# A change to a kernel

A Trainium2 kernel in Tile for eight cores. Each change is traced through the code before it is run; then its result is given, and at the end why.

## The inputs

From the reference program:

~~~python
D_MODEL = 1024
BATCH = 1
SEQ = 2048
DEPTH = 1
RET_WIDTH = D_MODEL // 2
RET_HEADS = 4
RET_HEAD_DIM = RET_WIDTH // RET_HEADS
CONV_WIDTH = D_MODEL - RET_WIDTH
CONV_GROUPS = 8
CONV_K = 3
MIX_WIDTH = RET_WIDTH + CONV_WIDTH
IN_COLS = 4 * RET_WIDTH + 3 * CONV_WIDTH
CHUNK = 128
ROPE_BASE = 10000.0
N_GROUPS = 8
EXPERTS_PER_GROUP = 8
N_EXPERTS = N_GROUPS * EXPERTS_PER_GROUP
TOP_K = 2
EXPERT_FF = D_MODEL // 2
MOE_BLOCK = 128
EPS = 1e-6
kernel_name = "hybrid_retention_shortconv_hiermoe"
_drawn_inputs = setup_float32
def setup_float32(seed: int = 0) -> dict:
    key = jax.random.key(0)
    ks = jax.random.split(key, 16)
    f32 = jnp.float32
    nrm = lambda k, shape, scale: jax.random.normal(k, shape, f32) * scale
    return {
        "x": nrm(ks[0], (BATCH, SEQ, D_MODEL), 1.0),
        "norm1_w": 1.0 + nrm(ks[1], (DEPTH, D_MODEL), 0.02),
        "w_in": nrm(ks[2], (DEPTH, D_MODEL, IN_COLS), D_MODEL ** -0.5),
        "ret_gn_w": 1.0 + nrm(ks[3], (DEPTH, RET_WIDTH), 0.02),
        "conv_w": nrm(ks[4], (DEPTH, CONV_K, CONV_WIDTH), CONV_K ** -0.5),
        "w_o": nrm(ks[5], (DEPTH, MIX_WIDTH, D_MODEL), MIX_WIDTH ** -0.5),
        "norm2_w": 1.0 + nrm(ks[6], (DEPTH, D_MODEL), 0.02),
        "router_g_w": nrm(ks[7], (DEPTH, D_MODEL, N_GROUPS), D_MODEL ** -0.5),
        "router_g_b": nrm(ks[8], (DEPTH, N_GROUPS), 0.01),
        "router_e_w": nrm(ks[9], (DEPTH, N_GROUPS, D_MODEL, EXPERTS_PER_GROUP), D_MODEL ** -0.5),
        "router_e_b": nrm(ks[10], (DEPTH, N_GROUPS, EXPERTS_PER_GROUP), 0.01),
        "w_gate": nrm(ks[11], (DEPTH, N_EXPERTS, D_MODEL, EXPERT_FF), D_MODEL ** -0.5),
        "w_up": nrm(ks[12], (DEPTH, N_EXPERTS, D_MODEL, EXPERT_FF), D_MODEL ** -0.5),
        "w_down": nrm(ks[13], (DEPTH, N_EXPERTS, EXPERT_FF, D_MODEL), EXPERT_FF ** -0.5),
        "final_norm_w": 1.0 + nrm(ks[14], (D_MODEL,), 0.02),
    }
def setup_float32(seed=0):
    import zlib
    import numpy as np
    out = dict(_drawn_inputs(seed))
    spreads = {}
    factors = {'ret_gn_w': 4.712,
     'norm2_w': 3.067,
     'router_g_b': 5.147,
     'router_e_b': 5.905,
     'final_norm_w': 2.873}
    for name, (base, spread) in spreads.items():
        noise = np.random.default_rng([zlib.crc32(name.encode()), seed]).standard_normal(out[name].shape)
        drawn = base * np.exp(spread * noise) if base else spread * noise
        out[name] = __import__('jax').numpy.asarray(drawn.astype(out[name].dtype))
    for name, factor in factors.items():
        out[name] = (out[name] * factor).astype(out[name].dtype)
    return out
def setup_inputs():
    return {k: jnp.asarray(v).astype(jnp.bfloat16) for k, v in setup_float32(0).items()}
~~~

## The kernel

This version passes the check below.

~~~python
import numpy as np
import concourse.bass as bass
import concourse.tile as tile
from concourse import mybir
from concourse.replica_groups import get_cc_xor_peer_info
F32 = mybir.dt.float32
BF16 = mybir.dt.bfloat16
F16 = mybir.dt.float16
I32 = mybir.dt.int32
U32 = mybir.dt.uint32
ALU = mybir.AluOpType
ACT = mybir.ActivationFunctionType
AX = mybir.AxisListType
GROUPS = [list(range(8))]
P = 128
D = 1024
EPS = 1e-6
PC = 64
RING1 = 10
RING2 = 6
NSLOT = 8 * PC
def input_shard_spec():
    ax = ("core_a", "core_b", "hbm")
    return {
        "w_gate": (None, ax, None, None),
        "w_up": (None, ax, None, None),
        "w_down": (None, ax, None, None),
    }
def _tables():
    f = np.float32
    half = 64
    inv = (f(10000.0) ** (-np.arange(half, dtype=f) / f(half))).astype(f)
    ang = np.arange(2048, dtype=f)[:, None] * inv[None, :]
    cos, sin = np.cos(ang.astype(np.float64)), np.sin(ang.astype(np.float64))
    rope = np.concatenate([cos, cos, -sin, sin], axis=1).astype(f)
    lg = np.log1p(-(2.0 ** (-5.0 - np.arange(4))))
    i = np.arange(P)
    qdec = np.exp(lg[None, :] * (i[:, None] + 1)) * (P ** -0.5)
    kdec = np.exp(-lg[None, :] * (i[:, None] + 1))
    ident = np.eye(P)
    tri = (i[None, :] >= i[:, None]).astype(f)
    tris = (i[None, :] > i[:, None]).astype(f)
    rowid = i[:, None] + P * np.arange(5)[None, :] + 1
    io8 = np.tile(np.arange(8)[None, :], (P, 1))
    cst = np.concatenate([ident, tri, qdec, kdec, rowid, io8, io8 + 1], axis=1).astype(f)
    cstb = np.concatenate([ident, tris], axis=1).astype(mybir.dt.np(BF16))
    csth = np.tile(np.arange(NSLOT)[None, :], (P, 1)).astype(np.float16)
    coef = np.zeros((8, 33))
    for r in range(8):
        for j in range(r):
            coef[r, j * 4:(j + 1) * 4] = np.exp(lg * 256 * (r - 1 - j))
        coef[r, 32] = 0.0 if r == 0 else 1.0
    coef = np.ascontiguousarray(np.tile(coef[:, None, :], (1, P, 1))).astype(f)
    cd = np.exp(lg * P)
    return rope, cst, cstb, csth, coef, cd
def kernel(tc, ins, outs):
    nc = tc.nc
    out = outs[0]
    rope_np, cst_np, cstb_np, csth_np, coef_np, cd = _tables()
    rope_d = nc.inline_tensor(rope_np, name="rope_tab")
    cst_d = nc.inline_tensor(cst_np, name="cst_tab")
    cstb_d = nc.inline_tensor(cstb_np, name="cstb_tab")
    csth_d = nc.inline_tensor(csth_np, name="csth_tab")
    coef_d = nc.inline_tensor(coef_np, name="coef_tab")
    send_d = nc.dram_tensor("moe_send", [NSLOT, D], BF16)
    recv_d = nc.dram_tensor("moe_recv", [NSLOT, D], BF16)
    acc_d = nc.dram_tensor("moe_acc", [NSLOT + P, D], BF16)
    back_d = nc.dram_tensor("moe_back", [NSLOT, D], BF16)
    x, w_in, w_o = ins["x"], ins["w_in"], ins["w_o"]
    wg_d, wu_d, wd_d = ins["w_gate"], ins["w_up"], ins["w_down"]
    pid = nc.partition_id()
    V, S, G, T = nc.vector, nc.scalar, nc.gpsimd, nc.tensor
    cpool = tc.sbuf_pool(name="const", bufs=1)
    cp = cpool.__enter__()
    wpool = tc.sbuf_pool(name="ring1", bufs=RING1)
    wp = wpool.__enter__()
    mpool = tc.sbuf_pool(name="mix", bufs=1)
    mp = mpool.__enter__()
    SYNC = mybir.DependencyInfo(mybir.DependencyClass.Sync, mybir.DependencyReason.DATA)
    ring = [wp]
    wdma = []
    def wload(view, chain=0):
        w = ring[0].tile([P, 4096], BF16, name="wt", tag="w")
        kk = view.shape[1]
        wv = w[:].rearrange("p (k n) -> p k n", k=kk)
        h = kk // 2
        for i in range(2):
            d = nc.sync.dma_start(out=wv[:, i * h:(i + 1) * h, :], in_=view[:, i * h:(i + 1) * h, :])
            if chain:
                tc.add_manual_dep(d.ins, wdma[-chain].ins.name, SYNC, reason="paced weight loads")
            wdma.append(d)
        return wv
    w_in_v = w_in[0].rearrange("(k p) n -> p k n", p=P)
    w_o_v = w_o[0].rearrange("(k p) n -> p k n", p=P)
    def load_win(j):
        return wload(w_in_v[:, :, j * 512:(j + 1) * 512])
    vecs = cp.tile([28, P], BF16, name="vecs")
    cstb = cp.tile([P, 256], BF16, name="cstb")
    nc.sync.dma_start(out=cstb[:], in_=cstb_d[:, :])
    nc.scalar.dma_start(out=vecs[0:8, :], in_=ins["norm1_w"][0, :].rearrange("(k p) -> k p", p=P))
    nc.scalar.dma_start(out=vecs[8:16, :], in_=ins["norm2_w"][0, :].rearrange("(k p) -> k p", p=P))
    nc.scalar.dma_start(out=vecs[16:28, :], in_=ins["conv_w"][0].rearrange("j (k p) -> (j k) p", p=P))
    x_sb = cp.tile([P, 2, D], BF16, name="x_sb")
    for t in range(2):
        nc.sync.dma_start(out=x_sb[:, t, :], in_=x[0, bass.ds(pid * 256 + t * P, P), :])
    xh = mp.tile([2, D], BF16, name="xh")
    nc.scalar.dma_start(out=xh[:], in_=x[0, bass.ds((pid * 256 + 2046) % 2048, 2), :])
    w_k = load_win(1)
    cst = cp.tile([P, cst_np.shape[1]], F32, name="cst")
    nc.scalar.dma_start(out=cst[:], in_=cst_d[:, :])
    coef = cp.tile([P, 33], F32, name="coef")
    nc.scalar.dma_start(out=coef[:], in_=coef_d[bass.ds(pid, 1), :, :].rearrange("a p c -> (a p) c"))
    rope = mp.tile([P, 2, 256], F32, name="rope")
    nc.scalar.dma_start(out=rope[:], in_=rope_d[bass.ds(pid * 256, 256), :].rearrange("(t p) d -> p t d", p=P))
    w_v = load_win(2)
    w_q = load_win(0)
    w_g = load_win(3)
    w_gc = load_win(5)
    w_u = load_win(6)
    w_gb = load_win(4)
    ident = cst[:, 0:128]
    tri = cst[:, 128:256]
    qdec = cst[:, 256:260]
    kdec = cst[:, 260:264]
    rowid = cst[:, 264:268]
    holeid = cst[:, 268:269]
    io8 = cst[:, 269:277]
    io8p1 = cst[:, 277:285]
    ident_b = cstb[:, 0:128]
    tris_b = cstb[:, 128:256]
    ones_b = cp.tile([P, P], BF16, name="ones_b")
    V.memset(ones_b[:], 1.0)
    mhalf = cp.tile([P, 8], F32, name="mhalf")
    G.memset(mhalf[:], -0.5)
    def late_loads():
        gnw = mp.tile([P, 512], BF16, name="gnw")
        nc.scalar.dma_start(out=gnw[:], in_=ins["ret_gn_w"][0, :].partition_broadcast(P))
        fnw = cp.tile([P, D], BF16, name="fnw")
        nc.scalar.dma_start(out=fnw[:], in_=ins["final_norm_w"][:].partition_broadcast(P))
        rbias = cp.tile([P, 72], BF16, name="rbias")
        nc.scalar.dma_start(out=rbias[:, 0:8], in_=ins["router_g_b"][0, :].partition_broadcast(P))
        nc.scalar.dma_start(out=rbias[:, 8:72], in_=ins["router_e_b"][0].rearrange("g e -> (g e)").partition_broadcast(P))
        rw_b = mp.tile([P, 8, 72], BF16, name="rw_b")
        nc.gpsimd.dma_start(out=rw_b[:, :, 0:8], in_=ins["router_g_w"][0].rearrange("(k p) g -> p k g", p=P))
        for g in range(8):
            nc.gpsimd.dma_start(out=rw_b[:, :, 8 + 8 * g:16 + 8 * g],
                                in_=ins["router_e_w"][0, g].rearrange("(k p) e -> p k e", p=P))
        csth = cp.tile([P, NSLOT], F16, name="csth")
        nc.scalar.dma_start(out=csth[:], in_=csth_d[:, :])
        zero = mp.tile([P, D], BF16, name="zero")
        G.memset(zero[:], 0.0)
        for c in range(5):
            if c < 4:
                nc.gpsimd.dma_start(out=send_d[c * P:(c + 1) * P, :], in_=zero[:])
            nc.gpsimd.dma_start(out=acc_d[c * P:(c + 1) * P, :], in_=zero[:])
        return gnw, fnw, rbias, rw_b, csth
    pA = tc.psum_pool(name="pA", bufs=2)
    psA = pA.__enter__()
    pB = tc.psum_pool(name="pB", bufs=2)
    psB = pB.__enter__()
    pC = tc.psum_pool(name="pC", bufs=2)
    psC = pC.__enter__()
    pMp = tc.psum_pool(name="pM", bufs=1)
    pM = pMp.__enter__()
    def rsqrt(o, i, n, np_=P):
        G.tensor_tensor(out=o, in0=i, in1=mhalf[0:np_, 0:n], op=ALU.pow)
    vps = psA.tile([P, 28], BF16, name="vps", tag="A")
    T.transpose(out=vps[:], in_=vecs[:], identity=ident_b[0:28, 0:28])
    vT = cp.tile([P, 28], F32, name="vT")
    V.tensor_copy(out=vT[:], in_=vps[:])
    xhi = mp.tile([P, 8, 258], BF16, name="xhi", tag="xhi")
    xlo = mp.tile([P, 8, 258], BF16, name="xlo", tag="xlo")
    for k in range(8):
        tp = (psA if k % 2 == 0 else psB).tile([P, 258], BF16, name="tp", tag="A" if k % 2 == 0 else "B")
        T.transpose(out=tp[:, 2:130], in_=x_sb[:, 0, k * P:(k + 1) * P], identity=ident_b)
        T.transpose(out=tp[:, 130:258], in_=x_sb[:, 1, k * P:(k + 1) * P], identity=ident_b)
        T.transpose(out=tp[:, 0:2], in_=xh[:, k * P:(k + 1) * P], identity=ident_b[0:2, 0:2])
        last_xhi = S.activation(out=xhi[:, k, :], in_=tp[:], func=ACT.Copy, scale=vT[:, k:k + 1])
        V.scalar_tensor_tensor(out=xlo[:, k, :], in0=tp[:], scalar=vT[:, k:k + 1], in1=xhi[:, k, :],
                               op0=ALU.mult, op1=ALU.subtract)
    rstd = cp.tile([P, 2], F32, name="rstd")
    rstdh = mp.tile([2, 1], F32, name="rstdh")
    junk = mp.tile([P, D], BF16, name="junk")
    ss = mp.tile([P, 3], F32, name="ss")
    with tc.issue_after(last_xhi.ins):
        for t in range(2):
            S.activation(out=junk[:], in_=x_sb[:, t, :], func=ACT.Square, accum_out=ss[:, t:t + 1])
        S.activation(out=junk[0:2, :], in_=xh[:], func=ACT.Square, accum_out=ss[0:2, 2:3])
    V.tensor_scalar(out=ss[:, 0:2], in0=ss[:, 0:2], scalar1=1.0 / D, scalar2=EPS, op0=ALU.mult, op1=ALU.add)
    V.tensor_scalar(out=ss[0:2, 2:3], in0=ss[0:2, 2:3], scalar1=1.0 / D, scalar2=EPS, op0=ALU.mult, op1=ALU.add)
    rsqrt(rstd[:], ss[:, 0:2], 2)
    rsqrt(rstdh[:], ss[0:2, 2:3], 1, 2)
    V.tensor_tensor(out=rstdh[:], in0=rstdh[:], in1=coef[0:2, 32:33], op=ALU.mult)
    def proj_tok(w, t):
        ps = psA.tile([P, 512], F32, name="pj", tag="A")
        for k in range(8):
            for s, src in enumerate((xhi, xlo)):
                T.matmul(out=ps[:], lhsT=src[:, k, 2 + t * P:2 + (t + 1) * P], rhs=w[:, k, :],
                         start=(k == 0 and s == 0), stop=(k == 7 and s == 1))
        return ps
    sk = mp.tile([P, 2, 4], F32, name="sk")
    sq = mp.tile([P, 2, 4], F32, name="sq")
    for t in range(2):
        V.tensor_scalar(out=sk[:, t, :], in0=kdec, scalar1=rstd[:, t:t + 1], scalar2=None, op0=ALU.mult)
        V.tensor_scalar(out=sq[:, t, :], in0=qdec, scalar1=rstd[:, t:t + 1], scalar2=None, op0=ALU.mult)
    rp = tc.sbuf_pool(name="ropet", bufs=1)
    rpp = rp.__enter__()
    order = {}
    def rope_evac(ps, sc, t, name):
        r = mp.tile([P, 4, P], F32, name=name, tag=name)
        a = rpp.tile([P, 4, P], F32, name="ra", tag="ra")
        V.tensor_tensor(out=a[:], in0=ps[:].rearrange("p (h d) -> p h d", h=4),
                        in1=sc[:, t, :].unsqueeze(2).to_broadcast([P, 4, P]), op=ALU.mult)
        b = rpp.tile([P, 4, P], F32, name="rb", tag="rb")
        V.tensor_tensor(out=b[:], in0=a[:], in1=rope[:, t, 0:128].unsqueeze(1).to_broadcast([P, 4, P]), op=ALU.mult)
        c = rpp.tile([P, 4, P], F32, name="rc", tag="rc")
        G.tensor_tensor(out=c[:, :, 0:64], in0=a[:, :, 64:128],
                        in1=rope[:, t, 128:192].unsqueeze(1).to_broadcast([P, 4, 64]), op=ALU.mult)
        order["pool"] = G.tensor_tensor(out=c[:, :, 64:128], in0=a[:, :, 0:64],
                        in1=rope[:, t, 192:256].unsqueeze(1).to_broadcast([P, 4, 64]), op=ALU.mult)
        order["dve"] = V.tensor_tensor(out=r[:], in0=b[:], in1=c[:], op=ALU.add)
        return r
    kr = [rope_evac(proj_tok(w_k, t), sk, t, f"kr{t}") for t in range(2)]
    with tc.issue_after(order["pool"].ins):
        gnw, fnw, rbias, rw_b, csth = late_loads()
    vv = []
    for t in range(2):
        ps = proj_tok(w_v, t)
        v_t = mp.tile([P, 4, P], F32, name=f"v{t}")
        S.activation(out=v_t[:], in_=ps[:].rearrange("p (h d) -> p h d", h=4), func=ACT.Copy, scale=rstd[:, t:t + 1])
        vv.append(v_t)
    kvA = mp.tile([P, 4, P], F32, name="kvA")
    Tst = mp.tile([P, 4, P], F32, name="Tst")
    for t in range(2):
        ps = psB.tile([P, 4, P], F32, name="kvps", tag="B")
        for h in range(4):
            T.matmul(out=ps[:, h, :], lhsT=kr[t][:, h, :], rhs=vv[t][:, h, :], start=(h == 0), stop=(h == 3),
                     skip_group_check=True)
        if t == 0:
            for h in range(4):
                S.activation(out=kvA[:, h, :], in_=ps[:, h, :], func=ACT.Copy, scale=float(cd[h]))
        else:
            for h in range(4):
                V.tensor_tensor(out=Tst[:, h, :], in0=ps[:, h, :], in1=kvA[:, h, :], op=ALU.add)
                S.activation(out=Tst[:, h, :], in_=Tst[:, h, :], func=ACT.Copy, scale=float(cd[h]))
    strecv = mp.tile([P, 8, 512], F32, name="strecv")
    with tc.collective(replica_groups=GROUPS, shared_outs=[strecv[:]], sems=1) as cc:
        inc = cc.remote_dma_broadcast_einops(strecv[:], Tst[:].rearrange("p h d -> p (h d)"),
                                             remote_sem=cc.sems[0], repeat="R p f -> S p R f")
        cc.wait_inc(cc.sems[0], inc, acquire=[strecv[:]])
    qr = [rope_evac(proj_tok(w_q, t), sq, t, f"qr{t}") for t in range(2)]
    kT, qT, AT = [], [], []
    for t in range(2):
        for nm, srcs, lst in (("kT", kr, kT), ("qT", qr, qT)):
            ps = psB.tile([P, 4, P], F32, name="tr", tag="B")
            for h in range(4):
                T.transpose(out=ps[:, h, :], in_=srcs[t][:, h, :], identity=ident)
            o = mp.tile([P, 4, P], F32, name=f"{nm}{t}")
            S.activation(out=o[:], in_=ps[:], func=ACT.Copy)
            lst.append(o)
    for t in range(2):
        ps = psB.tile([P, 4, P], F32, name="sc", tag="B")
        for h in range(4):
            T.matmul(out=ps[:, h, :], lhsT=kT[t][:, h, :], rhs=qT[t][:, h, :], start=(h == 0), stop=(h == 3),
                     skip_group_check=True)
        a = mp.tile([P, 4, P], F32, name=f"AT{t}", tag=f"kr{t}")
        V.tensor_tensor(out=a[:], in0=ps[:], in1=tri.unsqueeze(1).to_broadcast([P, 4, P]), op=ALU.mult)
        AT.append(a)
    gs = []
    for t in range(2):
        ps = proj_tok(w_g, t)
        g_t = mp.tile([P, 512], F32, name=f"g{t}")
        S.activation(out=g_t[:], in_=ps[:], func=ACT.Silu, scale=rstd[:, t:t + 1])
        G.tensor_tensor(out=g_t[:], in0=g_t[:], in1=gnw[:], op=ALU.mult)
        gs.append(g_t)
    wo = [wload(w_o_v[:, :, n * 512:(n + 1) * 512]) for n in range(2)]
    ew = {}
    def load_part(i, chain=0):
        e, part = divmod(i, 3)
        src = (wg_d, wu_d, wd_d)[part][0, e].rearrange("(k p) n -> p k n", p=P)
        ew[(e, part)] = wload(src, chain)
    for i in range(RING1):
        load_part(i)
    rb = mp.tile([P, 258], F32, name="rb")
    rbp = psB.tile([P, 258], F32, name="rbp", tag="B")
    rcol = mp.tile([P, P], F32, name="rcol")
    for t in range(2):
        V.tensor_copy(out=rcol[:], in_=rstd[:, t:t + 1].to_broadcast([P, P]))
        T.matmul(out=rbp[:, 2 + t * P:2 + (t + 1) * P], lhsT=rcol[:], rhs=ident, start=True, stop=True)
    rcolh = mp.tile([2, P], F32, name="rcolh")
    V.tensor_copy(out=rcolh[:], in_=rstdh[:].to_broadcast([2, P]))
    T.matmul(out=rbp[:, 0:2], lhsT=rcolh[:], rhs=ident[0:2, 0:2], start=True, stop=True)
    V.tensor_copy(out=rb[:], in_=rbp[:])
    rb2 = mp.tile([P, 258], F32, name="rb2")
    G.tensor_tensor(out=rb2[:], in0=rb[:], in1=rb[:], op=ALU.mult)
    mhi = mp.tile([P, 8, 256], BF16, name="mhi")
    mlo = mp.tile([P, 8, 256], BF16, name="mlo")
    cvp = tc.sbuf_pool(name="convt", bufs=2)
    cvt = cvp.__enter__()
    def proj_ch(w, m):
        ps = psA.tile([P, 258], F32, name="pc", tag="A")
        for k in range(8):
            for s, src in enumerate((xhi, xlo)):
                T.matmul(out=ps[:], lhsT=w[:, k, m * P:(m + 1) * P], rhs=src[:, k, :],
                         start=(k == 0 and s == 0), stop=(k == 7 and s == 1))
        return ps
    for m in range(4):
        gcp = proj_ch(w_gc, m)
        a = cvt.tile([P, 258], F32, name="cva", tag="cva")
        V.tensor_tensor(out=a[:], in0=gcp[:], in1=rb2[:], op=ALU.mult)
        up = proj_ch(w_u, m)
        c1 = cvt.tile([P, 258], F32, name="cvc", tag="cvc")
        V.tensor_tensor(out=c1[:], in0=up[:], in1=a[:], op=ALU.mult)
        b = cvt.tile([P, 256], F32, name="cvb", tag="cvb")
        V.tensor_scalar(out=b[:], in0=c1[:, 0:256], scalar1=vT[:, 16 + m:17 + m], scalar2=None, op0=ALU.mult)
        V.scalar_tensor_tensor(out=b[:], in0=c1[:, 1:257], scalar=vT[:, 20 + m:21 + m], in1=b[:], op0=ALU.mult, op1=ALU.add)
        V.scalar_tensor_tensor(out=b[:], in0=c1[:, 2:258], scalar=vT[:, 24 + m:25 + m], in1=b[:], op0=ALU.mult, op1=ALU.add)
        gbp = proj_ch(w_gb, m)
        gbr = cvt.tile([P, 256], F32, name="gbr", tag="gbr")
        V.tensor_tensor(out=gbr[:], in0=gbp[:, 2:258], in1=rb[:, 2:258], op=ALU.mult)
        G.tensor_tensor(out=b[:], in0=b[:], in1=gbr[:], op=ALU.mult)
        S.activation(out=mhi[:, 4 + m, :], in_=b[:], func=ACT.Copy)
        G.tensor_tensor(out=mlo[:, 4 + m, :], in0=b[:], in1=mhi[:, 4 + m, :], op=ALU.subtract)
    tmp = strecv
    for j in range(8):
        G.tensor_tensor(out=tmp[:, j, :].rearrange("p (h d) -> p h d", h=4),
                        in0=strecv[:, j, :].rearrange("p (h d) -> p h d", h=4),
                        in1=coef[:, 4 * j:4 * j + 4].unsqueeze(2).to_broadcast([P, 4, P]), op=ALU.mult)
    for st in (4, 2, 1):
        V.tensor_tensor(out=tmp[:, 0:st, :], in0=tmp[:, 0:st, :], in1=tmp[:, st:2 * st, :], op=ALU.add)
    prev = [tmp[:, 0, :].rearrange("p (h d) -> p h d", h=4)]
    prB = mp.tile([P, 4, P], F32, name="prB")
    for h in range(4):
        V.scalar_tensor_tensor(out=prB[:, h, :], in0=tmp[:, 0, h * P:(h + 1) * P], scalar=float(cd[h]), in1=kvA[:, h, :],
                               op0=ALU.mult, op1=ALU.add)
    prev.append(prB[:])
    for t in range(2):
        ps = psB.tile([P, 4, P], F32, name="ops", tag="B")
        for h in range(4):
            T.matmul(out=ps[:, h, :], lhsT=AT[t][:, h, :], rhs=vv[t][:, h, :], start=(h == 0), stop=False,
                     skip_group_check=True)
        for h in range(4):
            T.matmul(out=ps[:, h, :], lhsT=qT[t][:, h, :], rhs=prev[t][:, h, :], start=False, stop=(h == 3),
                     skip_group_check=True)
        st = mp.tile([P, 4, 6], F32, name=f"bst{t}")
        mv = mp.tile([P, 4, 2], F32, name=f"bmv{t}")
        for h in range(4):
            V.bn_stats(out=st[:, h, :], in_=ps[:, h, :])
        for h in range(4):
            V.bn_aggr(out=mv[:, h, :], in_=st[:, h, :])
        ve = mp.tile([P, 4], F32, name=f"bve{t}")
        V.tensor_scalar(out=ve[:], in0=mv[:, :, 1], scalar1=EPS, scalar2=None, op0=ALU.add)
        rsqrt(ve[:], ve[:], 4)
        on = mp.tile([P, 4, P], F32, name=f"on{t}", tag=f"qr{t}")
        for h in range(4):
            V.tensor_scalar(out=on[:, h, :], in0=ps[:, h, :], scalar1=mv[:, h, 0:1], scalar2=ve[:, h:h + 1],
                            op0=ALU.subtract, op1=ALU.mult)
        G.tensor_tensor(out=on[:], in0=on[:], in1=gs[t][:].rearrange("p (h d) -> p h d", h=4), op=ALU.mult)
        ps2 = psB.tile([P, 4, P], F32, name="rT", tag="B")
        for h in range(4):
            T.transpose(out=ps2[:, h, :], in_=on[:, h, :], identity=ident)
        S.activation(out=mhi[:, 0:4, t * P:(t + 1) * P], in_=ps2[:], func=ACT.Copy)
        V.tensor_tensor(out=mlo[:, 0:4, t * P:(t + 1) * P], in0=ps2[:], in1=mhi[:, 0:4, t * P:(t + 1) * P], op=ALU.subtract)
    Rw = mp.tile([P, 8, 72], F32, name="Rw")
    with tc.issue_after(order["dve"].ins):
        V.tensor_tensor(out=Rw[:], in0=rw_b[:], in1=vT[:, 8:16].unsqueeze(2).to_broadcast([P, 8, 72]), op=ALU.mult)
    x2 = cp.tile([P, 2, D], F32, name="x2")
    goh_b = cp.tile([P, 2, 8], BF16, name="goh_b")
    xm = cp.tile([P, 2, D], BF16, name="xm")
    meta = cp.tile([P, 2, 4], F16, name="meta")
    ss2 = cp.tile([P, 2, 2], F32, name="ss2")
    ssv = cp.tile([P, 2], F32, name="ssv")
    rmT = cp.tile([4, NSLOT], F32, name="rmT")
    mT = cp.tile([4, NSLOT], F32, name="mT")
    mps = pM.tile([4, NSLOT], F32, name="mps", tag="M")
    rstd2 = cp.tile([P, 2], F32, name="rstd2")
    destf = cp.tile([P, 2], F32, name="destf")
    desti = cp.tile([P, 2], I32, name="desti")
    sm = tc.sbuf_pool(name="small", bufs=2)
    smp = sm.__enter__()
    g1f = cp.tile([P, 2], F32, name="g1f")
    for t in range(2):
        for n in range(2):
            ps = psA.tile([P, 512], F32, name="po", tag="A")
            order = [4, 5, 6, 7, 0, 1, 2, 3]
            for i, k in enumerate(order):
                for s, src in enumerate((mhi, mlo)):
                    T.matmul(out=ps[:], lhsT=src[:, k, t * P:(t + 1) * P], rhs=wo[n][:, k, :],
                             start=(i == 0 and s == 0), stop=(i == 7 and s == 1))
            V.tensor_tensor(out=x2[:, t, n * 512:(n + 1) * 512], in0=ps[:], in1=x_sb[:, t, n * 512:(n + 1) * 512], op=ALU.add)
            S.activation(out=junk[:, 0:512], in_=x2[:, t, n * 512:(n + 1) * 512], func=ACT.Square, accum_out=ss2[:, t, n:n + 1])
        V.tensor_tensor(out=ssv[:, t:t + 1], in0=ss2[:, t, 0:1], in1=ss2[:, t, 1:2], op=ALU.add)
        V.tensor_scalar(out=ssv[:, t:t + 1], in0=ssv[:, t:t + 1], scalar1=1.0 / D, scalar2=EPS, op0=ALU.mult, op1=ALU.add)
        rsqrt(rstd2[:, t:t + 1], ssv[:, t:t + 1], 1)
        x2T = mp.tile([P, 8, P], F32, name=f"x2T{t}", tag=("xhi", "xlo")[t])
        for n in range(2):
            ps = psB.tile([P, 4, P], F32, name="xT", tag="B")
            for k in range(4):
                T.transpose(out=ps[:, k, :], in_=x2[:, t, (4 * n + k) * P:(4 * n + k + 1) * P], identity=ident)
            if n == 0:
                V.tensor_copy(out=x2T[:, 0:4, :], in_=ps[:])
            else:
                S.activation(out=x2T[:, 4:8, :], in_=ps[:], func=ACT.Copy)
        lps = psC.tile([P, 72], F32, name="lps", tag="C")
        for k in range(8):
            T.matmul(out=lps[:], lhsT=x2T[:, k, :], rhs=Rw[:, k, :], start=(k == 0), stop=(k == 7))
        lg = smp.tile([P, 72], F32, name="lg", tag="lg")
        V.scalar_tensor_tensor(out=lg[:], in0=lps[:], scalar=rstd2[:, t:t + 1], in1=rbias[:], op0=ALU.mult, op1=ALU.add)
        gm = smp.tile([P, 8], F32, name="gm", tag="gm")
        gi = smp.tile([P, 8], U32, name="gi", tag="gi")
        V.max(out=gm[:], in_=lg[:, 0:8])
        V.max_index(out=gi[:], in_max=gm[:], in_values=lg[:, 0:8])
        ng = smp.tile([P, 1], F32, name="ng", tag="ng")
        V.tensor_scalar(out=ng[:], in0=gm[:, 0:1], scalar1=-1.0, scalar2=None, op0=ALU.mult)
        gex = smp.tile([P, 8], F32, name="gex", tag="gex")
        gsum = smp.tile([P, 1], F32, name="gsum", tag="gsum")
        S.activation(out=gex[:], in_=lg[:, 0:8], func=ACT.Exp, bias=ng[:], accum_out=gsum[:])
        V.tensor_copy(out=g1f[:, t:t + 1], in_=gi[:, 0:1])
        V.tensor_scalar(out=goh_b[:, t, :], in0=io8, scalar1=g1f[:, t:t + 1], scalar2=None, op0=ALU.is_equal)
        S.activation(out=xm[:, t, :], in_=x2[:, t, :], func=ACT.Copy, scale=rstd2[:, t:t + 1])
        pps = psC.tile([P, 8], F32, name="pps", tag="C")
        T.matmul(out=pps[:], lhsT=tris_b, rhs=goh_b[:, t, :], start=True, stop=(t == 0))
        if t == 1:
            T.matmul(out=pps[:], lhsT=ones_b[:], rhs=goh_b[:, 0, :], start=False, stop=True)
        pen = smp.tile([P, 8], F32, name="pen", tag="pen")
        V.tensor_scalar(out=pen[:], in0=goh_b[:, t, :], scalar1=1.0, scalar2=1e30, op0=ALU.subtract, op1=ALU.mult)
        em = smp.tile([P, 8, 8], F32, name="em", tag="em")
        V.tensor_tensor(out=em[:], in0=lg[:, 8:72].rearrange("p (g e) -> p g e", g=8),
                        in1=pen[:].unsqueeze(2).to_broadcast([P, 8, 8]), op=ALU.add)
        pj = smp.tile([P, 8], F32, name="pj8", tag="pj8")
        V.tensor_tensor(out=pj[:], in0=pps[:], in1=goh_b[:, t, :], op=ALU.mult)
        pos = smp.tile([P, 1], F32, name="pos", tag="pos")
        V.tensor_reduce(out=pos[:], in_=pj[:], axis=AX.X, op=ALU.add)
        ov = smp.tile([P, 1], F32, name="ov", tag="ov")
        V.tensor_scalar(out=ov[:], in0=pos[:], scalar1=float(PC), scalar2=65536.0, op0=ALU.is_ge, op1=ALU.mult)
        V.scalar_tensor_tensor(out=destf[:, t:t + 1], in0=g1f[:, t:t + 1], scalar=float(PC), in1=pos[:], op0=ALU.mult, op1=ALU.add)
        V.tensor_tensor(out=destf[:, t:t + 1], in0=destf[:, t:t + 1], in1=ov[:], op=ALU.add)
        V.tensor_copy(out=desti[:, t:t + 1], in_=destf[:, t:t + 1])
        G.indirect_dma_start(out=send_d[:, :], out_offset=bass.IndirectOffsetOnAxis(ap=desti[:, t:t + 1], axis=0),
                             in_=xm[:, t, :], in_offset=None, bounds_check=NSLOT - 1, oob_is_err=False)
        emx = smp.tile([P, 8], F32, name="emx", tag="emx")
        ei = smp.tile([P, 8], U32, name="ei", tag="ei")
        emf = em[:].rearrange("p g e -> p (g e)")
        V.max(out=emx[:], in_=emf)
        V.max_index(out=ei[:], in_max=emx[:], in_values=emf)
        dd = smp.tile([P, 1], F32, name="dd", tag="dd")
        V.tensor_tensor(out=dd[:], in0=emx[:, 1:2], in1=emx[:, 0:1], op=ALU.subtract)
        ee = smp.tile([P, 1], F32, name="ee", tag="ee")
        S.activation(out=ee[:], in_=dd[:], func=ACT.Exp)
        Sel = smp.tile([P, NSLOT], F16, name="Sel", tag="Sel")
        V.tensor_scalar(out=Sel[:], in0=csth[:], scalar1=destf[:, t:t + 1], scalar2=None, op0=ALU.is_equal)
        ef = smp.tile([P, 2], F32, name="ef", tag="ef")
        V.tensor_copy(out=ef[:], in_=ei[:, 0:2])
        g8 = smp.tile([P, 1], F32, name="g8", tag="g8")
        V.tensor_scalar(out=g8[:], in0=g1f[:, t:t + 1], scalar1=8.0, scalar2=-1.0, op0=ALU.mult, op1=ALU.add)
        V.tensor_scalar(out=meta[:, t, 0:2], in0=ef[:], scalar1=g8[:], scalar2=None, op0=ALU.subtract)
        den = smp.tile([P, 1], F32, name="den", tag="den")
        V.tensor_scalar(out=den[:], in0=ee[:], scalar1=1.0, scalar2=gsum[:], op0=ALU.add, op1=ALU.mult)
        gt = smp.tile([P, 1], F32, name="gt", tag="gt")
        V.reciprocal(out=gt[:], in_=den[:])
        V.tensor_copy(out=meta[:, t, 2:3], in_=gt[:])
        V.tensor_tensor(out=meta[:, t, 3:4], in0=gt[:], in1=ee[:], op=ALU.mult)
        T.matmul(out=mps[:], lhsT=meta[:, t, :], rhs=Sel[:], start=(t == 0), stop=(t == 1))
    V.tensor_copy(out=mT[:], in_=mps[:])
    with tc.collective(replica_groups=GROUPS, shared_outs=[recv_d[:, :], rmT[:]], sems=2) as cc:
        inc0 = cc.remote_dma_broadcast_einops(rmT[:].rearrange("p (s c) -> p s c", s=8), mT[:].rearrange("p (s c) -> p s c", s=8),
                                              remote_sem=cc.sems[0], rearrange="R p S c -> S p R c")
        inc1 = cc.remote_dma_broadcast_einops(recv_d[:, :].flatten(), send_d[:, :].flatten(), remote_sem=cc.sems[1],
                                              rearrange="R (S c) -> S (R c)")
        cc.wait_inc(cc.sems[0], inc0, acquire=[rmT[:]])
        cc.wait_inc(cc.sems[1], inc1, acquire=[recv_d[:, :]])
    sm.__exit__(None, None, None)
    cvp.__exit__(None, None, None)
    rp.__exit__(None, None, None)
    mpool.__exit__(None, None, None)
    qpool = tc.sbuf_pool(name="moe", bufs=1)
    qp = qpool.__enter__()
    xpool = tc.sbuf_pool(name="moex", bufs=3)
    xp = xpool.__enter__()
    wpool2 = tc.sbuf_pool(name="ring2", bufs=RING2)
    ring[0] = wpool2.__enter__()
    for i in range(RING1, RING1 + RING2):
        load_part(i, 1 if i < RING1 + 3 else 3)
    tps = psC.tile([P, 4, 4], F32, name="tps", tag="C")
    for c in range(4):
        T.transpose(out=tps[:, c, :], in_=rmT[:, c * P:(c + 1) * P], identity=ident[0:4, 0:4])
    rmf = qp.tile([P, 4, 4], F32, name="rmf")
    V.tensor_copy(out=rmf[:], in_=tps[:])
    oh = qp.tile([P, 4, 2, 8], F32, name="oh")
    V.tensor_tensor(out=oh[:], in0=rmf[:, :, 0:2].unsqueeze(3).to_broadcast([P, 4, 2, 8]),
                    in1=io8p1.unsqueeze(1).unsqueeze(1).to_broadcast([P, 4, 2, 8]), op=ALU.is_equal)
    mm = qp.tile([P, 4, 8], BF16, name="mm")
    V.tensor_tensor(out=mm[:], in0=oh[:, :, 0, :], in1=oh[:, :, 1, :], op=ALU.add)
    sps = psC.tile([P, 4, 8], F32, name="sps", tag="C")
    T.matmul(out=sps[:], lhsT=tris_b, rhs=mm[:], start=True, stop=False, skip_group_check=True)
    for c in range(3):
        T.matmul(out=sps[:, c + 1:4, :], lhsT=ones_b[:], rhs=mm[:, c:c + 1, :].to_broadcast([P, 3 - c, 8]), start=False,
                 stop=(c == 2), skip_group_check=True)
    Bm = qp.tile([P, 4, 2, 2, 8], F16, name="Bm")
    G.tensor_tensor(out=Bm[:, :, :, 0, :], in0=oh[:], in1=rowid.unsqueeze(2).unsqueeze(2).to_broadcast([P, 4, 2, 8]), op=ALU.mult)
    G.tensor_tensor(out=Bm[:, :, :, 1, :], in0=oh[:], in1=rmf[:, :, 2:4].unsqueeze(3).to_broadcast([P, 4, 2, 8]), op=ALU.mult)
    posk = qp.tile([P, 4, 2], F32, name="posk")
    pt = qp.tile([P, 4, 2, 8], F32, name="pt")
    V.tensor_tensor(out=pt[:], in0=oh[:], in1=sps[:].unsqueeze(2).to_broadcast([P, 4, 2, 8]), op=ALU.mult)
    V.tensor_reduce(out=posk[:], in_=pt[:], axis=AX.X, op=ALU.add)
    lps2 = psC.tile([P, 2, 8], F32, name="lps2", tag="C")
    n = 0
    for c in range(4):
        for k in range(2):
            A = xp.tile([P, P], F16, name="A", tag="A")
            V.tensor_scalar(out=A[:], in0=csth[:, 0:P], scalar1=posk[:, c, k:k + 1], scalar2=None, op0=ALU.is_equal)
            T.matmul(out=lps2[:], lhsT=A[:], rhs=Bm[:, c, k, :, :], start=(n == 0), stop=(n == 7))
            n += 1
    gidx = qp.tile([P, 8], I32, name="gidx")
    V.tensor_scalar(out=gidx[:], in0=lps2[:, 0, :], scalar1=-1.0, scalar2=0.0, op0=ALU.add, op1=ALU.max)
    lst = qp.tile([P, 2, 8], F32, name="lst")
    V.tensor_copy(out=lst[:], in_=lps2[:])
    sidx = qp.tile([P, 8], I32, name="sidx")
    sfx = qp.tile([P, 8], F32, name="sfx")
    V.tensor_scalar(out=sfx[:], in0=lst[:, 0, :], scalar1=0.0, scalar2=holeid, op0=ALU.is_equal, op1=ALU.mult)
    V.scalar_tensor_tensor(out=sidx[:], in0=lst[:, 0, :], scalar=-1.0, in1=sfx[:], op0=ALU.add, op1=ALU.add)
    def gather(e):
        xg = xp.tile([P, D], BF16, name="xg", tag="xg")
        G.indirect_dma_start(out=xg[:], out_offset=None, in_=recv_d[:, :],
                             in_offset=bass.IndirectOffsetOnAxis(ap=gidx[:, e:e + 1], axis=0))
        return xg
    def expert_in(xg):
        tp = psC.tile([P, 8, P], BF16, name="xgt", tag="C")
        for k in range(8):
            T.transpose(out=tp[:, k, :], in_=xg[:, k * P:(k + 1) * P], identity=ident_b)
        hT = xp.tile([P, 8, P], BF16, name="hT", tag="hT")
        V.tensor_tensor(out=hT[:], in0=tp[:], in1=vT[:, 8:16].unsqueeze(2).to_broadcast([P, 8, P]), op=ALU.mult)
        return hT
    xgs = [gather(0), gather(1)]
    hT = expert_in(xgs[0])
    for e in range(8):
        wg, wu, wd = ew[(e, 0)], ew[(e, 1)], ew[(e, 2)]
        if e + 2 < 8:
            xgs.append(gather(e + 2))
        gp = psA.tile([P, 4, P], F32, name="gp", tag="A")
        up = psB.tile([P, 4, P], F32, name="up", tag="B")
        for ps, w in ((gp, wg), (up, wu)):
            for f in range(4):
                for k in range(8):
                    T.matmul(out=ps[:, f, :], lhsT=w[:, k, f * P:(f + 1) * P], rhs=hT[:, k, :],
                             start=(k == 0), stop=(k == 7))
        if e + 1 < 8:
            hT = expert_in(xgs[e + 1])
        sg = xp.tile([P, 4, P], F32, name="sg", tag="sg")
        S.activation(out=sg[:], in_=gp[:], func=ACT.Silu)
        aT = xp.tile([P, 4, P], BF16, name="aT", tag="aT")
        V.tensor_tensor(out=aT[:], in0=up[:], in1=sg[:], op=ALU.mult)
        yv = xp.tile([P, D], BF16, name="yv", tag="yv")
        for n in range(2):
            yp = (psA if n == 0 else psB).tile([P, 512], F32, name="yp", tag="A" if n == 0 else "B")
            for f in range(4):
                T.matmul(out=yp[:], lhsT=aT[:, f, :], rhs=wd[:, f, n * 512:(n + 1) * 512], start=(f == 0), stop=(f == 3))
            if n == 0:
                S.activation(out=yv[:, 0:512], in_=yp[:], func=ACT.Copy, scale=lst[:, 1, e:e + 1])
            else:
                V.tensor_scalar(out=yv[:, 512:1024], in0=yp[:], scalar1=lst[:, 1, e:e + 1], scalar2=None, op0=ALU.mult)
        G.indirect_dma_start(out=acc_d[:, :], out_offset=bass.IndirectOffsetOnAxis(ap=sidx[:, e:e + 1], axis=0),
                             in_=yv[:], in_offset=None, bounds_check=NSLOT + P - 1, oob_is_err=True, compute_op=ALU.add)
        if e == 0:
            ring[0] = wp
            for i in range(RING1 + RING2, 24):
                load_part(i, 3)
    with tc.collective(replica_groups=GROUPS, shared_outs=[back_d[:, :]], sems=1) as cc:
        inc = cc.remote_dma_broadcast_einops(back_d[:, :].flatten(), acc_d[0:NSLOT, :].flatten(), remote_sem=cc.sems[0],
                                             rearrange="R (S c) -> S (R c)")
        cc.wait_inc(cc.sems[0], inc, acquire=[back_d[:, :]])
    wpool2.__exit__(None, None, None)
    fpool = tc.sbuf_pool(name="fin", bufs=1)
    fp = fpool.__enter__()
    fin = qp.tile([P, 2, D], BF16, name="fin")
    frec = [fp.tile([P, 8, D], BF16, name=f"frec{t}") for t in range(2)]
    ov_ = out[0].rearrange("(r t p) f -> t p r f", t=2, p=P)
    for t in range(2):
        yt = qp.tile([P, D], BF16, name=f"yt{t}")
        G.indirect_dma_start(out=yt[:], out_offset=None, in_=back_d[:, :],
                             in_offset=bass.IndirectOffsetOnAxis(ap=desti[:, t:t + 1], axis=0))
        V.tensor_tensor(out=x2[:, t, :], in0=x2[:, t, :], in1=yt[:], op=ALU.add)
        ss3 = qp.tile([P, 1], F32, name=f"ss3{t}")
        jk = qp.tile([P, D], BF16, name=f"jk{t}")
        S.activation(out=jk[:], in_=x2[:, t, :], func=ACT.Square, accum_out=ss3[:])
        V.tensor_scalar(out=ss3[:], in0=ss3[:], scalar1=1.0 / D, scalar2=EPS, op0=ALU.mult, op1=ALU.add)
        rsqrt(ss3[:], ss3[:], 1)
        V.scalar_tensor_tensor(out=fin[:, t, :], in0=x2[:, t, :], scalar=ss3[:], in1=fnw[:], op0=ALU.mult, op1=ALU.mult)
    with tc.collective(replica_groups=GROUPS, shared_outs=[frec[0][:], frec[1][:]], sems=2) as cc:
        cc.wait_entry_barrier(synchronizes=[frec[0][:], frec[1][:]])
        for arm in tc.SwitchCoreId([mybir.EngineType.Pool, mybir.EngineType.SP, mybir.EngineType.Activation]):
            rank = arm.logical % 8
            peers = [get_cc_xor_peer_info(arm.logical - rank + r, r, node_id_4=arm.node_id_4) for r in range(8)]
            me = peers[rank]
            for t in range(2):
                cc.remote_dma(frec[t][:, rank, :], fin[:, t, :], remote_sem=cc.sems[t], pid=me.peer_pid,
                              routing_id=me.peer_routing_id, dma_engine_mask=me.peer_dma_mask)
            if rank == 0:
                total = sum(p.peer_dma_mask.bit_count() for p in peers)
                for t in range(2):
                    cc.wait_inc(cc.sems[t], total, acquire=[frec[t][:]])
                for t in range(2):
                    for h in range(2):
                        (nc.sync if h == 0 else nc.scalar).dma_start(
                            out=ov_[t, :, 4 * h:4 * h + 4, :], in_=frec[t][:, 4 * h:4 * h + 4, :])
    for pool in (fpool, xpool, qpool, wpool, pMp, pC, pB, pA, cpool):
        pool.__exit__(None, None, None)
~~~

## The check

Each version is built for the chip and then run in the instruction-level simulator with its race detector on. The run must end, and the outputs must be finite and agree with the reference within bounds. A version can fail by a data race, a semaphore race, a deadlock, NaN or inf, wrong values, a read of memory that it has not written, or a refusal by the build. The simulator fills memory that was never written with NaN and refuses most reads of bytes that still belong to an earlier tile. Tile gives a tile its slot at its first write; tiles of one tag take their slots in the order in which the code first writes them, while other ready work may be reordered; a deadlock over slots is found when the kernel is built.

## Change 1, to the kernel above

~~~diff
--- before.py
+++ after.py
@@ -132,28 +132,25 @@
     V.memset(ones_b[:], 1.0)
     mhalf = cp.tile([P, 8], F32, name="mhalf")
     G.memset(mhalf[:], -0.5)
+    zero = mp.tile([P, D], BF16, name="zero")
+    G.memset(zero[:], 0.0)
+    gnw = mp.tile([P, 512], BF16, name="gnw")
+    nc.sync.dma_start(out=gnw[:], in_=ins["ret_gn_w"][0, :].partition_broadcast(P))
+    rw_b = mp.tile([P, 8, 72], BF16, name="rw_b")
+    nc.sync.dma_start(out=rw_b[:, :, 0:8], in_=ins["router_g_w"][0].rearrange("(k p) g -> p k g", p=P))
+    for g in range(8):
+        nc.sync.dma_start(out=rw_b[:, :, 8 + 8 * g:16 + 8 * g],
+                          in_=ins["router_e_w"][0, g].rearrange("(k p) e -> p k e", p=P))
+    rbias = cp.tile([P, 72], BF16, name="rbias")
+    nc.sync.dma_start(out=rbias[:, 0:8], in_=ins["router_g_b"][0, :].partition_broadcast(P))
+    nc.sync.dma_start(out=rbias[:, 8:72], in_=ins["router_e_b"][0].rearrange("g e -> (g e)").partition_broadcast(P))
+    csth = cp.tile([P, NSLOT], F16, name="csth")
+    nc.sync.dma_start(out=csth[:], in_=csth_d[:, :])
+    fnw = cp.tile([P, D], BF16, name="fnw")
     def late_loads():
-        gnw = mp.tile([P, 512], BF16, name="gnw")
-        nc.scalar.dma_start(out=gnw[:], in_=ins["ret_gn_w"][0, :].partition_broadcast(P))
-        fnw = cp.tile([P, D], BF16, name="fnw")
-        nc.scalar.dma_start(out=fnw[:], in_=ins["final_norm_w"][:].partition_broadcast(P))
-        rbias = cp.tile([P, 72], BF16, name="rbias")
-        nc.scalar.dma_start(out=rbias[:, 0:8], in_=ins["router_g_b"][0, :].partition_broadcast(P))
-        nc.scalar.dma_start(out=rbias[:, 8:72], in_=ins["router_e_b"][0].rearrange("g e -> (g e)").partition_broadcast(P))
-        rw_b = mp.tile([P, 8, 72], BF16, name="rw_b")
-        nc.gpsimd.dma_start(out=rw_b[:, :, 0:8], in_=ins["router_g_w"][0].rearrange("(k p) g -> p k g", p=P))
-        for g in range(8):
-            nc.gpsimd.dma_start(out=rw_b[:, :, 8 + 8 * g:16 + 8 * g],
-                                in_=ins["router_e_w"][0, g].rearrange("(k p) e -> p k e", p=P))
-        csth = cp.tile([P, NSLOT], F16, name="csth")
-        nc.scalar.dma_start(out=csth[:], in_=csth_d[:, :])
-        zero = mp.tile([P, D], BF16, name="zero")
-        G.memset(zero[:], 0.0)
-        for c in range(5):
-            if c < 4:
-                nc.gpsimd.dma_start(out=send_d[c * P:(c + 1) * P, :], in_=zero[:])
-            nc.gpsimd.dma_start(out=acc_d[c * P:(c + 1) * P, :], in_=zero[:])
-        return gnw, fnw, rbias, rw_b, csth
+        nc.sync.dma_start(out=send_d[:, :].rearrange("(c p) d -> p c d", p=P), in_=zero[:].unsqueeze(1).to_broadcast([P, 4, D]))
+        nc.sync.dma_start(out=acc_d[:, :].rearrange("(c p) d -> p c d", p=P), in_=zero[:].unsqueeze(1).to_broadcast([P, 5, D]))
+        nc.sync.dma_start(out=fnw[:], in_=ins["final_norm_w"][:].partition_broadcast(P))
     pA = tc.psum_pool(name="pA", bufs=2)
     psA = pA.__enter__()
     pB = tc.psum_pool(name="pB", bufs=2)
@@ -221,8 +218,6 @@
         order["dve"] = V.tensor_tensor(out=r[:], in0=b[:], in1=c[:], op=ALU.add)
         return r
     kr = [rope_evac(proj_tok(w_k, t), sk, t, f"kr{t}") for t in range(2)]
-    with tc.issue_after(order["pool"].ins):
-        gnw, fnw, rbias, rw_b, csth = late_loads()
     vv = []
     for t in range(2):
         ps = proj_tok(w_v, t)
@@ -281,6 +276,8 @@
         ew[(e, part)] = wload(src, chain)
     for i in range(RING1):
         load_part(i)
+        if i == 1:
+            late_loads()
     rb = mp.tile([P, 258], F32, name="rb")
     rbp = psB.tile([P, 258], F32, name="rbp", tag="B")
     rcol = mp.tile([P, P], F32, name="rcol")
@@ -496,6 +493,13 @@
     for c in range(3):
         T.matmul(out=sps[:, c + 1:4, :], lhsT=ones_b[:], rhs=mm[:, c:c + 1, :].to_broadcast([P, 3 - c, 8]), start=False,
                  stop=(c == 2), skip_group_check=True)
+    cps = psC.tile([1, 8], F32, name="cps", tag="C")
+    for c in range(4):
+        T.matmul(out=cps[:], lhsT=ones_b[:, 0:1], rhs=mm[:, c, :], start=(c == 0), stop=(c == 3))
+    cnt = qp.tile([1, 8], I32, name="cnt")
+    V.tensor_scalar(out=cnt[:], in0=cps[:], scalar1=1.0, scalar2=128.0, op0=ALU.max, op1=ALU.min)
+    _, cvals = nc.values_load_multi_w_load_instructions(cnt[0:1, 0:8], engines=(mybir.EngineType.PE,), min_val=1, max_val=P)
+    moves = [nc.tensor.move_shape([nc.tensor.shape_register(e)], [[(1, cvals[e])]]) for e in range(8)]
     Bm = qp.tile([P, 4, 2, 2, 8], F16, name="Bm")
     G.tensor_tensor(out=Bm[:, :, :, 0, :], in0=oh[:], in1=rowid.unsqueeze(2).unsqueeze(2).to_broadcast([P, 4, 2, 8]), op=ALU.mult)
     G.tensor_tensor(out=Bm[:, :, :, 1, :], in0=oh[:], in1=rmf[:, :, 2:4].unsqueeze(3).to_broadcast([P, 4, 2, 8]), op=ALU.mult)
@@ -539,11 +543,13 @@
             xgs.append(gather(e + 2))
         gp = psA.tile([P, 4, P], F32, name="gp", tag="A")
         up = psB.tile([P, 4, P], F32, name="up", tag="B")
-        for ps, w in ((gp, wg), (up, wu)):
-            for f in range(4):
-                for k in range(8):
-                    T.matmul(out=ps[:, f, :], lhsT=w[:, k, f * P:(f + 1) * P], rhs=hT[:, k, :],
-                             start=(k == 0), stop=(k == 7))
+        sr = nc.tensor.shape_register(e)
+        with tc.issue_after(moves[e].ins):
+            for ps, w in ((gp, wg), (up, wu)):
+                for f in range(4):
+                    for k in range(8):
+                        T.matmul(out=ps[:, f, :].shape_from_register(sr), lhsT=w[:, k, f * P:(f + 1) * P],
+                                 rhs=hT[:, k, :].shape_from_register(sr), start=(k == 0), stop=(k == 7))
         if e + 1 < 8:
             hT = expert_in(xgs[e + 1])
         sg = xp.tile([P, 4, P], F32, name="sg", tag="sg")
~~~

### Trace

1. The diff, hunk by hunk.
 - Hunk 1: `zero`, `gnw`, `rw_b`, `rbias`, `csth` are created and loaded early. The loads move from the Activation and Pool queues to SP. `fnw` is only named early. `late_loads()` now zeroes `send_d` and `acc_d` with one DMA each and loads `fnw`.
 - Hunk 2: the `issue_after(order["pool"].ins)` block goes.
 - Hunk 3: `late_loads()` runs after `load_part(1)`.
 - Hunk 4: `cps` (tag "C", `[1, 8]`), `cnt` (I32), eight PE register values, eight shape registers.
 - Hunk 5: the gate and up matmuls take their moving count and output count from register `e`. Tags "A" and "B", tiles `gp` and `up`.

2. Is each moved tile written before its first read? `gnw` is read by `G.tensor_tensor(out=g_t[:], in0=g_t[:], in1=gnw[:], ...)`, `rw_b` by the `Rw` product, `rbias` by `lg`, `csth` by `Sel` and `A`. All four now come from the outer scope and their DMAs are printed before those reads. `rw_b` columns are 0:8 and then 8 + 8g to 16 + 8g, ending at 72, so all are covered. `rbias` is covered by 0:8 and 8:72. `fnw` is written in `late_loads()`, long before the final product. The source and destination are bf16 (`csth` F16 to F16), so there is no cast and an SP queue is legal. Closed by those writes.

3. Is the zeroing complete and ordered? `send_d` has 512 rows, viewed as 4 × 128; `acc_d` has `NSLOT + P` = 640 rows, viewed as 5 × 128. The SBUF source has partitions in dim 0 and a repeat step of 0 in dim 1; the DMA page allows a repeated source. The destinations name each element once. The scatter into `send_d` is traced later, and the accumulate into `acc_d` later still. Tile tracks the write-after-write on these tensors and waits for completion, so queue order is not what is relied on. The descriptors are 2 KiB runs: 128 × 5 / 16 = 40 per engine, far below 65,535. Closed.

4. Does the new place disturb the weight ring? `load_part(i)` for i = 0 to 9 appends two entries each to `wdma`; `late_loads()` appends none, so `wdma[-chain]` means the same weight DMAs as before. The removed `issue_after` held only scheduling edges; the data waits belong to the tiles and tensors. No slot loop arises: the late DMAs write `fnw` and DRAM and read `zero`, which is written once by a Pool memset and has its own slot. Closed.

5. Does `cps` form a slot cycle in tag "C" with two buffers? The order of first writes is `tps`, `sps`, `cps`, `lps2`. `tps` frees after the `rmf` copy. `cps` takes that slot; `mm`, its operand, derives from `rmf`. `lps2` can take the slot of `sps`, freed by the `pt` product, which needs only `oh` and `sps`. No reader waits on a later tile. Closed.

6. Is the counting legal and right? `ones_b[:, 0:1]` is [128, 1], `mm[:, c, :]` is [128, 8], the output is [1, 8] in one bank, with `start` at c = 0 and `stop` at c = 3. Its bank differs from that of `sps`. The result is the number of received rows per local expert. VectorE clamps it to 1..128 into `cnt`, an SBUF I32 write; the write-width rule for PSUM is not involved. The value load names PE and bounds 1..P. The body of the loader and of `move_shape` is not printed, so their semaphores cannot be traced. `issue_after(moves[e].ins)` puts each gate and up matmul of expert e behind its shape move on the same engine.

7. Do the dynamic matmuls contract correctly? `lhsT` is [128, 128] static, `rhs` is [128, cnt], the output is [128, cnt] at the start of each 128-column block. Partitions remain dim 0. For f = 0, k = 0, `start` clears the bank's bits and overwrites; k = 1..7 add over the same cnt columns. f = 1's `start` clears the bits of f = 0, whose group is finished. So columns 0..cnt-1 of each block are right.

8. Who writes columns cnt..127? `gp` is [P, 4, P] and the only writes to it are the shaped matmuls. The consumers were not narrowed: `S.activation(out=sg[:], in_=gp[:], func=ACT.Silu)` reads all 512 columns, and `V.tensor_tensor(out=aT[:], in0=up[:], in1=sg[:], op=ALU.mult)` reads all of `up`. A core receives 8 × 64 = 512 slots at most, with two experts for each occupied one; 2048 tokens over 8 groups average 256 per core, giving about 512 selections over 8 experts, or 64 per expert. Even all slots full gives 1024 / 8 = 128 on average, so with holes some expert is below 128. With cnt = 64, each block leaves 64 columns unwritten, 256 of 512 in the bank.

9. What is in those columns? For e = 0, the tag "A" slot was last filled by a `po` tile, all 512 columns, and the tag "B" slot by an `xT` tile, also full. For e = 1, `gp` and `yp` alternate in tag "A", so `gp` of e = 1 takes the slot of `gp` of e = 0, whose tail itself came from `po`. For e = 7 the pattern is the same: the tails are an earlier tile's bytes. PSUM keeps bytes that a matmul does not write; the Trainium skill's PSUM page says `first_mm` clears bits only and unwritten bytes stay readable as old data.

10. Would the stale columns alone spoil the output? Token column j of `aT` becomes row j of `yp`. For j at or above cnt, `lst[:, 1, e]` is 0, and `sidx` is -1 + holeid = 512 + j, a row of `acc_d` outside the 512 returned ones. Stale contents are finite projections and residual values, so finite times 0 is 0. Numerically the spill is harmless, and wrong values or NaN are not the expected failure.

11. Does the check nonetheless object? The stated rule is that the simulator refuses most reads of bytes that still belong to an earlier tile. At e = 0 the Silu read of `gp[:]` covers bytes last written under `po`; the tile `gp` never wrote them at run time. A rule keyed to the bytes actually written rejects this; only a rule that credits the whole static output pattern to the shaped matmul would accept it. The printed lines offer no memset of either tile.

12. Weighing. The moved loads, the zeroing and tag "C" close. The value-load internals stay untraced. The first fault met is the full-width read of a partly written PSUM tile at the first expert with a count under 128, on any schedule: `in_=gp[:]` or `in0=up[:]`. The numerical result would survive it, which leaves some chance of a pass, but the forecast is a refused read of another tile's data.

Verdict before the run: it reads memory that it has not written, or goes out of bounds (chance of passing: 24 in 100).

### Result

The version read memory that it had not written, or went out of bounds.

~~~text
concourse.bass_interp.WorkerFailure: Worker process crashed during simulation: 1 (exit code 1), 2 (exit code 1), 3 (exit code 1), 4 (exit code 1), 5 (exit code 1), 7 (exit code 1), 8 (exit code 1)
Worker 1 raised RuntimeError: Attempt to read data for psum tensor gp_1386 (id: 61) accessed memory that's potentially conflicting with
- po_1047 (line 381, id: 50)
(The other workers' errors are in this exception's `raised`, and on stderr.)
~~~

## Trying a fix

Steps 8 and 11 found it: the reader `gp_1386` (id 61) is `gp`, whose columns past the count still belong to `po_1047` (line 381, id 50). `up` has the same gap over `xT`. Zeroing both tiles first supplies every column and keeps the shaped matmuls.

~~~diff
--- before.py
+++ after.py
@@ -544,4 +544,6 @@
         gp = psA.tile([P, 4, P], F32, name="gp", tag="A")
         up = psB.tile([P, 4, P], F32, name="up", tag="B")
+        V.memset(gp[:], 0.0)
+        V.memset(up[:], 0.0)
         sr = nc.tensor.shape_register(e)
         with tc.issue_after(moves[e].ins):
~~~

The memsets own all 512 fp32 columns before the matmuls; `start` clears bits, not data, so the tails stay 0 and `aT` gets 0 there. No tile is added, and slot order in tags "A" and "B" stays. Tile should order each memset before the shaped writes. The risk is that the failed read hid a fault in the register loads or in how shaped operands are tracked; a pass is likelier. Chance of passing: 77 in 100.

The patched version passed the check.

The pass confirms that zeroing `gp` and `up` under their own tiles closes the refused read; no run tested either memset alone. On a chip the patched version was not run. By the code the patch only quiets the check: the tails now hold 0.0 and the shaped matmuls stay, but the returned rows are the same with and without it. It adds two full-width VectorE writes per expert: the gate matmuls must wait for the one of `gp`, the up matmuls for the one of `up`. For this check no other place needed mending.

## Why change 1 failed

The rule that decides is the check's: most reads of bytes that still belong to an earlier tile are refused, this one among them, however harmless their values.

In the kernel before change 1 the same reads were protected by the full-width `out=ps[:, f, :]` and `rhs=hT[:, k, :]`: each matmul wrote all 128 columns of its block.

By the code a chip should not be harmed (not run): the tail rows are scaled by 0 and stay outside `acc_d[0:NSLOT, :]`.

On a chip. Only the checker objects to this; by the code and the pages no harm to the result on a chip follows (not run).

The trace in hindsight. The forecast was right. Steps 8 and 9 decided it, and both hold. Recounted: four `po` tiles are the last to fill tag "A" before `gp`, so its slot does hold one; 256 of 512 columns are stale at cnt = 64; holes get -1 + 513 + j = 512 + j; 640 runs over 16 engines are 40 each. Step 11 left open whether the checker credits the whole static pattern to a shaped matmul; the message settles that it does not. Step 6 rested on left-out lines, the value load and `move_shape`; the patched version passed with them in place, which shows that they work in this check but does not show how their semaphores are ordered. The trace named no second fault, and the run of the patched version showed none.

To carry over. When a matmul's output is shortened to a run-time count, check every later read of that PSUM tile: a read still at full width meets the slot's former tile, or bytes never written, unless the remaining columns were written under the same tile.
